# A change to a kernel

A Trainium2 kernel in Tile. Each change is traced through the code before it is run; then its result is given, and at the end why.

## The inputs

From the reference program:

~~~python
D_MODEL = 1024
BATCH = 1
SEQ = 1024
DEPTH = 1
PLE_DIM = 256
ATTN_HEADS = 8
ATTN_KV_HEADS = 2
ATTN_HEAD_DIM = 64
ATTN_GROUPS = ATTN_HEADS // ATTN_KV_HEADS
WINDOW = 128
ATTN_BLOCK = 128
ROPE_THETA = 10000.0
DN_HEADS = 4
DN_HEAD_DIM = 128
DN_CONV = 4
DN_CHUNK = 64
D_FF = 4 * D_MODEL
EPS = 1e-6
ATTN_Q = ATTN_HEADS * ATTN_HEAD_DIM
ATTN_KV = ATTN_KV_HEADS * ATTN_HEAD_DIM
DN_W = DN_HEADS * DN_HEAD_DIM
MIX_WIDTH = ATTN_Q + DN_W
SPLIT_SIZES = (ATTN_Q, ATTN_KV, ATTN_KV, DN_W, DN_W, DN_W, DN_W, DN_HEADS, DN_HEADS)
D_IN = sum(SPLIT_SIZES)
CONV_CH = 3 * DN_W
CHUNK = 64
N_META = 16
Q_BLOCK = 128
CONV_W = 256
CONV_K = 3
MLA_HEADS = 8
QK_NOPE = 64
QK_ROPE = 32
QK_HEAD = QK_NOPE + QK_ROPE
V_HEAD = 64
MLA_W = MLA_HEADS * V_HEAD
Q_RANK = 256
KV_RANK = 128
RET_HEADS = 4
RET_HEAD = 64
RET_W = RET_HEADS * RET_HEAD
D_MIX = CONV_W + MLA_W + RET_W
IN_SPLITS = (CONV_W, CONV_W, CONV_W, CONV_W, Q_RANK, KV_RANK, QK_ROPE, MLA_W, RET_W, RET_W, RET_W, RET_W)
def setup_inputs(seed=0):
    out = dict(first_inputs(seed))
    for name, value in second_inputs(seed + 1).items():
        if name != "x":
            out[name + "_2"] = value
    return out
def setup_inputs(seed=0):
    import zlib
    import numpy as np
    out = dict(_drawn_inputs(seed))
    spreads = {}
    factors = {'norm_mix': 3.377,
     'dn_norm': 5.652,
     'sinks': 8.0,
     'norm_mlp': 2.946,
     'norm_ple': 173.474,
     'conv_b_2': 33.397,
     'q_a_norm_2': 8.0,
     'kv_a_norm_2': 8.0,
     'q_norm_2': 8.0,
     'k_norm_2': 8.0,
     'ret_norm_2': 14.861}
    for name, (base, spread) in spreads.items():
        noise = np.random.default_rng([zlib.crc32(name.encode()), seed]).standard_normal(out[name].shape)
        drawn = base * np.exp(spread * noise) if base else spread * noise
        out[name] = __import__('jax').numpy.asarray(drawn.astype(out[name].dtype))
    for name, factor in factors.items():
        out[name] = (out[name] * factor).astype(out[name].dtype)
    return out
~~~

## The kernel

This version passes the check below. Parts that the changes do not touch are left out, as marked.

~~~python
import math
from contextlib import ExitStack
import numpy as np
import concourse.bass as bass
import concourse.tile as tile
from concourse import mybir
from concourse._compat import with_exitstack
F32 = mybir.dt.float32
F32R = mybir.dt.float32r
I32 = mybir.dt.int32
AF = mybir.ActivationFunctionType
ALU = mybir.AluOpType
AX = mybir.AxisListType
P = 128
D = 1024
NT = 1024
HT = 512
# ... lines 18 to 24 stand in the diff
HOLD1 = 4.0
HOLD2 = 2.0
WAIT0 = 8.0
NEG = -1e30
MAGIC = float(0x5F3759DF)
LOG1P = [2.0 / (2 * i + 1) for i in range(9)]
RET_G = [1.0 - 2.0 ** (-5 - h) for h in range(4)]
VEC = {}
CON = {}
def _cols(table, spec):
    at = 0
# ... lines 36 to 54 left out
def two_blocks_kernel(ctx: ExitStack, tc: tile.TileContext, a: dict, out: bass.AP):
    nc = tc.nc
    V, S, G, T = nc.vector, nc.scalar, nc.gpsimd, nc.tensor
    PS = bass.MemoryType.PSUM
# ... lines 59 to 66 left out
    def merge(*streams):
        live = [[g, w, 0.0, 0.0, None] for g, w in streams]
        while live:
            for s in live:
                if s[4] and s[4]():
                    s[4] = None
                    s[2] = max(s[2], s[1] * min([o[2] / o[1] for o in live if not o[4] and o is not s] or [0.0]))
            free = [s for s in live if not s[4] and s[3] <= clock[0]]
            if not free:
                s = min([s for s in live if not s[4]], key=lambda s: s[3])
                yield s[3] - clock[0]
                free = [s]
            s = min(free, key=lambda s: s[2] / s[1])
            at = clock[0]
            try:
                wait = next(s[0])
            except StopIteration:
                live.remove(s)
                continue
            s[2] += clock[0] - at
            s[3] = clock[0]
            if callable(wait):
                s[4] = wait
            elif isinstance(wait, tuple):
                s[1], s[2] = wait[0], s[2] * wait[0] / s[1]
            else:
                s[3] += wait or 0.0
            yield
    def weave(*streams):
        for _ in merge(*streams):
            pass
# ... lines 98 to 102 left out
    wp = ctx.enter_context(tc.tile_pool(name="wp", bufs=2))
    xp = ctx.enter_context(tc.tile_pool(name="xp", bufs=8))
    sm = ctx.enter_context(tc.tile_pool(name="sm", bufs=4))
    bks = ctx.enter_context(ExitStack())
    mx = bks.enter_context(tc.tile_pool(name="mx", bufs=2, space=PS))
    de = bks.enter_context(tc.tile_pool(name="de", bufs=2, space=PS))
    bk = bks.enter_context(tc.tile_pool(name="bk", bufs=4, space=PS))
# ... lines 110 to 126 left out
    def rsqrt(x, n, pool=None, rows=P):
# ... lines 128 to 133 left out
        for _ in range(3):
# ... lines 135 to 138 left out
    def bank(pool, tag, bufs):
        return lambda shape, name: pool.tile(shape, F32, tag=tag, name=name, bufs=bufs)
# ... lines 141 to 146 left out
        raw = wp.tile([P, n], F32, tag="raw", name="raw", padded_shape=[P, 1024], bufs=3)
        nc.sync.dma_start(raw, src)
        if dst is None:
            hi = wp.tile([P, n], F32R, tag="whi", name="whi", padded_shape=[P, 1024])
# ... lines 151 to 161 left out
    def new_x(pool=None):
        pool = pool or xp
        return ([pool.tile([P, HT], F32R, tag="xh", name="xh", bufs=8) for _ in range(KT)],
                [pool.tile([P, HT], F32R, tag="xl", name="xl", bufs=8) for _ in range(KT)])
    def load_x(src, x_pool, pool, tag, order=range(KT)):
        x = new_x(x_pool)
        for k in order:
            ld = pool.tile([P, HT], F32, tag=tag, name="ld", bufs=2)
            nc.sync.dma_start(ld, src[:, k, :])
            split(x[0][k], x[1][k], ld)
        return x
    def project_fm(src, x, emit, bank):
        hi, lo, raw = load_w(src, 1024)
        ps = bank([P, HT], "ps_fm")
# ... lines 176 to 178 left out
        emit(ps, raw)
    def project_steps(src, x, emit, bank):
        hi, lo, raw = load_w(src, 1024)
        ps = bank([P, HT], "ps_fm")
# ... lines 183 to 187 left out
        emit(ps, raw)
    def project_tm(srcs, n, x, emit, bank, order=(0, 1, 2, 3)):
        ps = [bank([P, n], "ps_tm") for _ in range(4)]
        for i in order:
            hi, lo, raw = load_w(srcs[i], 2 * n)
            for t in range(4):
                ts_ = slice(t * 128, t * 128 + 128)
                for kk in range(2):
                    k = 2 * i + kk
                    c = slice(kk * n, kk * n + n)
                    first, last = i == order[0] and kk == 0, i == order[3] and kk == 1
                    mm(ps[t], x[0][k][:, ts_], hi[:, c], first, False)
                    mm(ps[t], x[0][k][:, ts_], lo[:, c], False, False)
                    mm(ps[t], x[1][k][:, ts_], hi[:, c], False, last)
        for t in range(4):
            emit(t, ps[t])
    def norm(pool, h, gain, bank, dest=None, plain=None):
        acc = pool.tile([P, HT], F32, tag="n_acc", name="n_acc", bufs=1)
        for k in range(KT):
            if k == 0:
                S.activation(acc, h[:, 0, :], AF.Square)
                continue
            sq = pool.tile([P, HT], F32, tag="n_sq", name="n_sq", bufs=2)
            S.activation(sq, h[:, k, :], AF.Square)
            V.tensor_tensor(acc, acc, sq, op=ALU.add)
        yield 4.0
        ss = bank([P, 4], "n_ss")
# ... lines 215 to 220 left out
        rb = bank([P, HT], "n_rb")
        for t in range(4):
            mm(rb[:, t * 128:t * 128 + 128], r[:, t:t + 1].to_broadcast([P, P]), ident, True, True)
        for k in range(KT):
# ... lines 225 to 229 left out
            split(dest[0][k], dest[1][k], u)
        yield 12.0 if plain is None else 6.0
    def split(hi, lo, x):
        S.activation(hi, x, AF.Copy)
        V.tensor_tensor(lo, x, hi.bitcast(F32), op=ALU.subtract)
    def out_mlp(half, h, yp, bank):
        yx = load_x(y_d[half], xp, yp, "rsq")
# ... lines 237 to 239 left out
        for f in range(8):
            project_fm(a["w_o"][f], yx,
                       lambda ps, raw, f=f: V.tensor_tensor(h[:, f, :], h[:, f, :], ps, op=ALU.add), bank)
            yield
        m = new_x()
        yield from norm(yp, h, vc("norm_mlp"), bank, dest=m)
        def up(g, ys):
            for i in range(4):
                yh = yp.tile([P, HT], F32R, tag="yh", name="yh", bufs=6)
                yl = yp.tile([P, HT], F32R, tag="yl", name="yl", bufs=6)
                def emit(ps, raw, yh=yh, yl=yl):
# ... lines 251 to 254 left out
                    split(yh, yl, q)
                project_fm(a["w_up"][4 * g + i], m, emit, bank)
                ys.append((yh, yl))
                yield
        def down(g, ys):
            for cb in range(4):
                hi, lo, _ = load_w(a["w_down"][g, cb], 1024)
                for f2 in range(2):
                    ps = bank([P, HT], "ps_dn")
# ... lines 264 to 269 left out
        prev = []
        yield from up(0, prev)
        for g in range(8):
            nxt = []
            if g < 7:
                yield from up(g + 1, nxt)
            yield from down(g, prev)
            prev = nxt
    def gate_final(half, h, gp, x_pool, bank):
        t0 = half * HT
        pT = [gp.tile([P, 2, HT], F32R, tag=f"pT{i}", name="pT") for i in range(2)]
        for t in range(4):
            pt_ = gp.tile([P, 256], F32, tag="p_in", name="p_in", bufs=1)
            nc.sync.dma_start(pt_, a["p"][t0 + t * 128:t0 + t * 128 + 128, :])
            pp = bank([P, 2, P], "p_pp")
            for k in range(2):
                trans(pp[:, k, :], pt_[:, k * 128:k * 128 + 128], ident)
            split(pT[0][:, :, t * 128:t * 128 + 128], pT[1][:, :, t * 128:t * 128 + 128], pp)
        yield
        gx = new_x(x_pool)
        yield from norm(gp, h, vc("norm_ple"), bank, dest=gx)
        for f in range(8):
            wph, wpl, _ = load_w(a["w_pp"][f], 256)
            pl = bank([P, HT], "ple_ps")
# ... lines 294 to 298 left out
            def emit(ps, raw):
# ... lines 300 to 303 left out
            project_fm(a["w_pg"][f], gx, emit, bank)
            yield
        yield from norm(gp, h, vc("norm_final"), bank, plain=h)
        u = new_x(x_pool)
        yield from norm(gp, h, vc("ln_w_2"), bank, dest=u)
# ... lines 309 to 311 left out
        for t in range(4 * half):
            for n in range(2):
                xo = gp.tile([P, HT], F32, tag="x_out", name="x_out", bufs=2)
                pp = bank([P, HT], "xo_pp")
# ... lines 316 to 322 left out
    with ExitStack() as c1:
        md = c1.enter_context(tc.tile_pool(name="md", bufs=1))
        c1a = ctx.enter_context(ExitStack())
        m1 = c1a.enter_context(tc.tile_pool(name="m1", bufs=1))
        c1p = m1.tile([P, NC1], F32, name="con1")
# ... lines 328 to 331 left out
        kT = m1.tile([P, 5 * P], F32, name="kT")
        halo = m1.tile([P, 12, 3], F32, name="halo")
        sink8 = m1.tile([P, 8], F32, name="sink8")
        V.tensor_scalar(sink8, vc("sinks"), 8.0, None, op0=ALU.mult)
        nea = md.tile([P, 4], F32, name="nea")
        S.activation(nea, vc("a_log"), AF.Exp)
        V.tensor_scalar(nea, nea, -1.0, None, op0=ALU.mult)
        l_d = [dr.tile([4, P, 4, P], F32, name=f"l_d{i}") for i in range(2)]
        t_d = [dr.tile([4, P, 4, P], F32, name=f"t_d{i}") for i in range(2)]
        zero = m1.tile([P, 4, P], F32, tag="a_y", name="zero")
        G.memset(zero, 0.0)
        for i in range(2):
            for c in range(4):
                G.dma_start(t_d[i][c], zero)
# ... lines 346 to 351 stand in the diff
            tmp = m1.tile([P, 10, 32], F32, tag="a_y", name="a_tmp")
            v3 = qkv[:, 0:640].rearrange("p (h d) -> p h d", d=64)
            r3 = rt.rearrange("p (h d) -> p h d", d=64)
            cs = bh(k1("cosA")[:, tg * 32:tg * 32 + 32], 10)
            sn = bh(k1("sinA")[:, tg * 32:tg * 32 + 32], 10)
            t1, t2, o1, o2 = v3[:, :, 0:32], v3[:, :, 32:64], r3[:, :, 0:32], r3[:, :, 32:64]
            G.tensor_tensor(o1, t1, cs, op=ALU.mult)
            G.tensor_tensor(tmp, t2, sn, op=ALU.mult)
            G.tensor_tensor(o1, o1, tmp, op=ALU.subtract)
            G.tensor_tensor(o2, t2, cs, op=ALU.mult)
            G.tensor_tensor(tmp, t1, sn, op=ALU.mult)
            G.tensor_tensor(o2, o2, tmp, op=ALU.add)
            return rt
        def attention_scores(half, t, qkv, rt, out_):
            tg = half * 4 + t
            vt = m1.tile([P, 2, 2, 64], F32R, tag="a_v", name="a_v", bufs=3)
            vhl[tg] = vt
            for g in range(2):
                src = qkv[:, 640 + 64 * g:704 + 64 * g]
                split(vt[:, g, g, :], vt[:, g, 1 - g, :], src)
            pq = mx.tile([P, HT], F32, tag="mx", name="a_pq")
            for j in range(4):
                trans(pq[:, j * 128:j * 128 + 128], rt[:, j * 128:j * 128 + 128], ident)
            pk = mx.tile([P, P], F32, tag="mx", name="a_pk")
            trans(pk, rt[:, 512:640], ident)
            qT = m1.tile([P, HT], F32, tag="a_qT", name="a_qT", bufs=2)
# ... lines 378 to 382 left out
            mxs = m1.tile([P, 8], F32, tag="a_mx", name="a_mx", bufs=2)
            den = m1.tile([P, 8], F32, tag="a_den", name="a_den", bufs=2)
            pr = {}
            for jp in range(2):
                sc = [mx.tile([P, 2, 256], F32, tag="mx", name="a_sc") for _ in range(2)]
                for jj in range(2):
                    j = 2 * jp + jj
                    for g in range(2):
                        rows = slice(64 * g, 64 * g + 64)
# ... lines 392 to 398 stand in the diff
                        V.tensor_tensor_reduce(
                            out=s[:, jj, lo_:], in0=sc[g][:, jj, lo_:], in1=k1("maskA")[:, lo_:], scale=1.0,
                            scalar=sink8[:, i:i + 1], op0=ALU.add, op1=ALU.max, accum_out=mxs[:, i:i + 1])
                    i0 = 4 * g + 2 * jp
                    V.tensor_scalar(mxs[:, i0:i0 + 2], mxs[:, i0:i0 + 2], -0.125, None, op0=ALU.mult)
                    for i in (i0, i0 + 1):
                        S.activation(pr[i][:, lo_:], pr[i][:, lo_:], AF.Exp, bias=mxs[:, i:i + 1],
                                     scale=0.125, accum_out=den[:, i:i + 1])
                yield
            es = m1.tile([P, 8], F32, tag="a_es", name="a_es", bufs=2)
# ... lines 409 to 414 left out
            out_.append(pr)
        def attention_values(half, t, pr):
            tg = half * 4 + t
            y32 = m1.tile([P, HT], F32, tag="a_y", name="a_y")
            tmp2 = m1.tile([P, HT], F32, tag="a_rt", name="a_y2", bufs=2)
            for g in range(2):
                parts = []
                for kb in range(2):
                    if kb == 0 and tg == 0:
                        continue
                    pp = mx.tile([P, HT], F32, tag="mx", name="a_pp")
                    for j in range(4):
                        trans(pp[:, j * 128:j * 128 + 128], pr[4 * g + j][:, kb * 128:kb * 128 + 128], ident)
                    ph = m1.tile([P, HT], F32R, tag="a_ph", name="a_ph", bufs=2)
                    pl = m1.tile([P, HT], F32R, tag="a_pl", name="a_pl", bufs=2)
                    split(ph, pl, pp)
                    parts += [(vhl[tg - 1 + kb][:, g].rearrange("p a d -> p (a d)"), ph),
                              (vhl[tg - 1 + kb][:, g].rearrange("p a d -> p (a d)"), pl)]
                po = mx.tile([P, HT], F32, tag="mx", name="a_po")
                for n, (l, r) in enumerate(parts):
                    mm(po, l, r, n == 0, n == len(parts) - 1)
                own, oth = slice(64 * g, 64 * g + 64), slice(64 - 64 * g, 128 - 64 * g)
                S.activation(tmp2[own], po[oth], AF.Copy)
                V.tensor_tensor(y32[own], po[own], tmp2[own], op=ALU.add)
                yield
            G.dma_start(y_d[half][:, 0:4, t * 128:t * 128 + 128], y32.rearrange("p (j q) -> p j q", j=4))
# ... lines 441 to 479 left out
        def conv_silu(half, f, ps, gt):
            acc = m1.tile([P, HT], F32, tag="c_a", name="c_a", bufs=3)
            th = m1.tile([P, HT], F32, tag="c_t", name="c_t", bufs=3)
# ... lines 483 to 494 left out
            if f < 8:
                S.activation(acc, th, AF.Square)
                def sums():
                    ps_ = bk.tile([P, 4], F32, tag="bk", name="c_ss")
                    for t in range(4):
                        mm(ps_[:, t:t + 1], acc[:, t * 128:t * 128 + 128], ones[:, 0:1], True, True)
                    V.tensor_copy(gt["ss"][:, f // 4, :, f % 4], ps_)
                late.append(sums)
        def delta_scales(gt):
            ss = gt["ss"].rearrange("p n c h -> p (n c h)")
# ... lines 505 to 510 left out
            V.tensor_tensor(vbf, sk, gt["beta"], op=ALU.mult)
            V.scalar_tensor_tensor(cc, vbf, -1.0, sk, op0=ALU.mult, op1=ALU.mult)
            V.tensor_scalar(vbf, vbf, 0.5, None, op0=ALU.mult)
            V.tensor_tensor(nce, cc, gt["eg"], op=ALU.mult)
            gt.update(sq=sq, cc=cc, nce=nce, vbf=vbf)
# ... lines 516 to 519 left out
        def delta_pre(half, c, gt):
            v4 = lambda x: x.rearrange("p (h d) -> p h d", h=4)
            qT, kT2 = load_qk(half, c)
            e = md.tile([P, 4, P], F32, tag="d_e", name="d_e", bufs=2)
            G.dma_start(e, gt["gct"][4 * c:4 * c + 4, :].unsqueeze(0).to_broadcast([P, 4, P]))
            for h in range(4):
                S.activation(e[:, h, :], e[:, h, :], AF.Abs, bias=gt["gc"][:, 4 * c + h:4 * c + h + 1], scale=-1.0)
            S.activation(e, e, AF.Exp, scale=-1.0)
            e1 = md.tile([P, 4, P], F32, tag="d_e1", name="d_e1")
            G.tensor_tensor(e1, e, bh(tril, 4), op=ALU.mult)
            G.tensor_tensor(e, e, bh(triu, 4), op=ALU.mult)
            pkk = de.tile([P, 4, P], F32, tag="de", name="d_pkk")
            pkq = de.tile([P, 4, P], F32, tag="de", name="d_pkq")
            for h in range(4):
                mm(pkk[:, h, :], kT2[:, h, :], kT2[:, h, :], True, True)
            for h in range(4):
                mm(pkq[:, h, :], kT2[:, h, :], qT[:, h, :], True, True)
            L = md.tile([P, 4, P], F32, tag="d_L", name="d_L", bufs=4)
            for h in range(4):
                V.scalar_tensor_tensor(L[:, h, :], pkk[:, h, :], gt["cc"][:, 4 * c + h:4 * c + h + 1], e1[:, h, :],
                                       op0=ALU.mult, op1=ALU.mult)
            G.dma_start(l_d[half][c], L)
            at = md.tile([P, HT], F32, tag="d_at", name="d_at", bufs=4)
            V.tensor_tensor(v4(at), pkq, e, op=ALU.mult)
            return dict(at=at, L=L)
        def delta_solve(half, pre):
            xt = md.tile([64, 32, 32], F32, tag="d_qk", name="f_x", bufs=2)
            tm = md.tile([64, HT], F32, tag="d_e1", name="f_t")
            def diag(m, b):
                return m[32 * b:32 * b + 32, :, 32 * b:32 * b + 32].rearrange("r h c -> h r c")
            for c in range(4):
                for b in range(4):
                    G.dma_start(xt[16 * c + 4 * b:16 * c + 4 * b + 4], diag(l_d[half][c], b))
            for j in range(1, 31):
                n = 31 - j
                tv = tm[:, 0:n * j].rearrange("p (a b) -> p a b", b=j)
                V.tensor_tensor(tv, xt[:, j + 1:, j:j + 1].to_broadcast([64, n, j]),
                                xt[:, j:j + 1, 0:j].to_broadcast([64, n, j]), op=ALU.mult)
                V.tensor_tensor(xt[:, j + 1:, 0:j], xt[:, j + 1:, 0:j], tv, op=ALU.add)
            V.memset(xt.rearrange("p r c -> p (r c)")[:, 0:1024:33], 1.0)
            for c in range(4):
                for b in range(4):
                    G.dma_start(diag(t_d[half][c], b), xt[16 * c + 4 * b:16 * c + 4 * b + 4])
            for c in range(4):
                dd = md.tile([P, 4, P], F32, tag="d_dd", name="d_dd", bufs=2)
                G.dma_start(dd, t_d[half][c])
                dt = md.tile([P, 4, P], F32, tag="d_dt", name="d_dt")
                V.transpose(dt.rearrange("p h c -> p (h c)"), dd.rearrange("p h c -> p (h c)"))
                Lo = pre[c]["L"]
                for b in range(4):
                    bs = slice(32 * b, 32 * b + 32)
                    G.memset(Lo[bs, :, bs], 0.0)
                def four(l, r, name):
                    p_ = de.tile([P, 4, P], F32, tag="de", name=name)
                    for h in range(4):
                        mm(p_[:, h, :], l[:, h, :], r[:, h, :], True, True)
                    return p_
                pn = four(dt, Lo, "s_pn")
                pnt = four(Lo, dt, "s_pnt")
                N = md.tile([P, 4, P], F32, tag="s_N", name="s_N")
                S.activation(N, pn, AF.Copy)
                y = md.tile([P, 4, P], F32, tag="s_y", name="s_y", bufs=2)
                V.tensor_tensor(y, pnt, bh(ident, 4), op=ALU.add)
                for _ in range(2):
                    py = four(N, y, "s_py")
                    y = md.tile([P, 4, P], F32, tag="s_y", name="s_y", bufs=2)
                    V.tensor_tensor(y, py, bh(ident, 4), op=ALU.add)
                pt = four(dd, y, "s_pt")
                S.activation(Lo, pt, AF.Copy)
                pre[c]["tt"] = Lo
        def delta_kv(half, c, gt, pr):
            v4 = lambda x: x.rearrange("p (h d) -> p h d", h=4)
            i4 = slice(4 * c, 4 * c + 4)
            qT, kT2 = load_qk(half, c)
            vT = md.tile([P, 4, P], F32, tag="d_e", name="d_v", bufs=2)
            G.dma_start(vT, qkv_d[half][:, 8:12, c * 128:c * 128 + 128])
            pk = de.tile([P, 4, P], F32, tag="de", name="d_pk")
            for h in range(4):
                trans(pk[:, h, :], kT2[:, h, :], ident)
            kd = md.tile([P, HT], F32, tag="d_kd", name="d_kd", bufs=2)
            V.tensor_tensor(v4(kd), pk, bc(gt["kdf"][:, i4], 128), op=ALU.mult)
            pv = de.tile([P, 4, P], F32, tag="de", name="d_pv")
# ... lines 602 to 604 left out
            V.tensor_tensor(v4(vb), pv, bc(gt["vbf"][:, i4], 128), op=ALU.mult)
            pr.update(qT=qT, kT2=kT2, kd=kd, vb=vb, sq=gt["sq"][:, i4], nce=gt["nce"][:, i4])
        def delta_scan(half, c, gt, pr, gz):
# ... lines 608 to 633 left out
            else:
                for h in range(4):
                    V.scalar_tensor_tensor(S1[:, hs[h]], S0[:, hs[h]], gt["egl"][:, 4 * c + h:4 * c + h + 1], pst[:, hs[h]],
# ... lines 637 to 644 left out
            else:
# ... lines 646 to 648 left out
                V.tensor_tensor(v4(o), v4(pqs), bc(gt["eg"][:, i4], 128), op=ALU.mult)
# ... lines 650 to 667 left out
        def gate_z(ps):
            th = m1.tile([P, HT], F32, tag="c_t", name="z_t", bufs=3)
            S.activation(th, ps, AF.Tanh, scale=0.5)
            gz = md.tile([P, HT], F32, tag="z_g", name="z_g", bufs=4)
            V.scalar_tensor_tensor(gz, th, 1.0, ps, op0=ALU.add, op1=ALU.mult)
            V.scalar_tensor_tensor(gz.rearrange("p (h d) -> p h d", h=4), gz.rearrange("p (h d) -> p h d", h=4), 0.5,
                                   bh(vc("dn_norm"), 4), op0=ALU.mult, op1=ALU.mult)
            return gz
        def project1(half):
            t0 = half * HT
# ... lines 678 to 685 stand in the diff
                        nc.sync.dma_start(xs[i][n], a["x"][t0 + t * 128:t0 + t * 128 + 128, n * HT:n * HT + HT])
                        sq = m1.tile([P, HT], F32, tag="c_t", name="x_sq", bufs=3)
                        S.activation(sq, xs[i][n], AF.Square, accum_out=ms[:, t, n:n + 1])
                cs = slice(tp * 256, tp * 256 + 256)
                for kq in range(4):
                    pp = bk.tile([P, 2, 2, P], F32, tag="bk", name="x_pp")
                    for kk in range(2):
                        k = 2 * kq + kk
                        for i in range(2):
                            trans(pp[:, kk, i, :], xs[i][k // 4][:, (k % 4) * 128:(k % 4) * 128 + 128], ident)
                        (S.copy if kk else V.tensor_copy)(xr[k][:, cs], pp[:, kk].rearrange("p t q -> p (t q)"))
            r4 = m1.tile([P, 4], F32, tag="x_ms", name="x_ms", bufs=2)
            V.tensor_tensor(r4, ms[:, :, 0], ms[:, :, 1], op=ALU.add)
            V.tensor_scalar(r4, r4, 1.0 / D, EPS, op0=ALU.mult, op1=ALU.add)
            r = rsqrt(r4, 4)
            rb = bk.tile([P, HT], F32, tag="bk", name="x_rb")
            for t in range(4):
                mm(rb[:, t * 128:t * 128 + 128], r[:, t:t + 1].to_broadcast([P, P]), ident, True, True)
            u = new_x()
            for k in range(KT):
                xk = xr[k]
                nc.sync.dma_start(x_d[half][:, k, :], xk)
                uk = m1.tile([P, HT], F32, tag="c_t", name="x_u", bufs=3)
                V.scalar_tensor_tensor(uk, rb, vc("norm_mix")[:, k:k + 1], xk, op0=ALU.mult, op1=ALU.mult)
                split(u[0][k], u[1][k], uk)
            qkv = [m1.tile([P, 776], F32, tag="qkv", name="qkv", bufs=4) for _ in range(4)]
            for g in range(2):
                def emit(t, ps, g=g):
                    (V.tensor_copy if g else S.copy)(qkv[t][:, 388 * g:388 * g + 388], ps)
                project_tm([a["w_at"][g, i] for i in range(4)], 388, u, emit, bank(bk, "bk", 4))
            ba = m1.tile([P, 4, 8], F32, tag="ba", name="ba", bufs=2)
            for t in range(4):
# ... lines 718 to 732 stand in the diff
                    project_fm(a["w_dn"][f], u, lambda ps, raw, f=f: conv_silu(half, f, ps, gt), bank(bk, "bk", 4))
                    if len(late) > 1:
                        late.pop(0)()
            for fn in late:
                fn()
            late.clear()
# ... lines 739 to 745 stand in the diff
            delta_solve(half, pre)
            for c in range(2):
                delta_kv(half, c, gt, pre[c])
            for c in range(4):
# ... lines 750 to 758 stand in the diff
        ha, ha_end = pool_at("ha", "right")
        h0 = ha.tile([P, KT, HT], F32, name="h0")
        for _ in out_mlp(0, h0, yp, bank(bk, "bk", 4)):
            pass
    bks.close()
    pm, _ = pool_at("pm")
    con2 = pm.tile([P, NC2], F32, name="con2")
    nc.scalar.dma_start(con2, a["con2"])
    def k2(name, rows=P):
# ... lines 768 to 789 left out
    def meta_norm(tp, b):
        xm = [tp.tile([16, HT], F32, tag="x_out", name="xm", bufs=2) for _ in range(2)]
        ss = tp.tile([P, 2], F32, name="m_ss")[:16]
# ... lines 793 to 798 left out
        r = rsqrt(ss[:, 0:1], 1, tp, rows=16)
# ... lines 800 to 805 left out
    def meta_product(p_, raw, m, cols=slice(0, 16)):
        for k in range(KT):
            mm(p_, raw[:, k * m:k * m + m], um[:, k, cols], k == 0, k == KT - 1)
    def latents(half, u, st, lt, b):
        cT = [st.tile([P, 3, HT], F32R, name=f"cT{i}") for i in range(2)]
        sqs = []
        for n in range(3):
            gn = vc("lat_g")[:, n:n + 1]
            def emit(ps, raw):
                sq = st.tile([P, HT], F32, tag="kn", name="l_sq", bufs=2)
                S.activation(sq, ps, AF.Square)
                sqs.append(sq)
# ... lines 818 to 821 left out
                if n == 2 and half == 0:
                    pc = b([P, 16], "pc")
                    meta_product(pc, raw, 128)
                    ck = st.tile([P, 2, 16], F32, name="ckm")
                    ckm = [st.tile([P, 16], F32R, name=f"ckm{i}") for i in range(2)]
                    S.activation(ck[:, 0, :], pc, AF.Square)
                    V.tensor_scalar(ck[:, 1, :], pc, gn, None, op0=ALU.mult)
                    split(ckm[0], ckm[1], ck[:, 1, :])
                    lt["ckm"], lt["sqm"] = ckm, ck[:, 0, :]
            project_fm(a["w_lat"][n], u, emit, b)
            yield
        w64 = st.tile([P, KT, 64], F32R, tag="sq", name="w64")
        raw = load_w(a["w_kr"], 256, (w64[:, :, 0:32], w64[:, :, 32:64]), "p (k c) -> p k c")[2]
# ... lines 835 to 838 left out
        kf = st.tile([64, HT + 16], F32, tag="sq", name="kf")
# ... lines 840 to 852 left out
        ms = st.tile([P, 9], F32, name="l_ms")
# ... lines 854 to 860 left out
        lt["r"] = rsqrt(ms, 9, st)
# ... lines 862 to 866 left out
        kr = st.tile([P, 5, 5, 32], F32, name="kr")
# ... lines 868 to 873 left out
        skr = st.tile([P, 5], F32, name="skr")
# ... lines 875 to 885 left out
    def kv_tile(st, rows, ck, rkv, kr, skr, vdram, kcol, b1, b2):
        kv = [b1([P, 4, P], "kv_ps")[:rows] for _ in range(2)]
# ... lines 888 to 893 left out
        vdst = st.tile([P, 8, 64], F32, tag="kv_v", name="kv_v")[:rows]
        kn = st.tile([P, 8, 96], F32, tag="kn", name="kv_kn", bufs=2)[:rows]
# ... lines 896 to 899 left out
        sq = st.tile([P, 8, 96], F32, tag="sq", name="kv_sq")[:rows, :, 0:64]
        ss = st.tile([P, 8], F32, tag="ss", name="kv_ss", bufs=2)[:rows]
# ... lines 902 to 904 left out
        r = rsqrt(ss, 8, st, rows=rows)
        V.tensor_tensor(kn[:, :, 0:64], kn[:, :, 0:64], bc(r, 64), op=ALU.mult)
        G.tensor_tensor(kn[:, :, 64:96], bh(kr, 8), bc(r, 32), op=ALU.mult)
        def turn():
            kT = st.tile([96, 8, P], F32, tag="kT", name="kv_kT")[:, :, :rows]
# ... lines 910 to 916 left out
    def q_tile(st, half, t, cT, rq, b1, b2):
        tg = half * 4 + t
        ts_ = slice(t * 128, t * 128 + 128)
        pq = [b1([P, 4, 96], "q_ps") for _ in range(2)]
# ... lines 921 to 927 left out
        qn = st.tile([P, 8, 96], F32, tag="kn", name="q_n", bufs=2)
        for n in range(2):
            S.activation(qn[:, 4 * n:4 * n + 4, :], pq[n], AF.Copy, scale=rq)
        ss = st.tile([P, 8], F32, tag="ss", name="q_ss", bufs=2)
        sq = st.tile([P, 8, 96], F32, tag="sq", name="q_sq")
# ... lines 933 to 935 left out
        r = rsqrt(ss, 8, st)
        qr = st.tile([P, 2, 8, 32], F32, tag="kv_v", name="q_r")
# ... lines 938 to 941 left out
        def turn():
            qT = st.tile([96, 8, P], F32, tag="kT", name="q_T")
# ... lines 944 to 951 left out
    def heads(half, u, side, b, b1, b2):
        st, st_end = pool_at(f"st{half}", side)
        lt = {}
        yield from latents(half, u, st, lt, b)
        yield from mla_gates(half, u, st, b)
        turn = None
        for name, n in (("w_ukv", 512), ("w_uq", 768)):
            for i in range(2):
                lt_w[i] = st.tile([P, 1536], F32R, tag=f"lw{i}", name="lw")
# ... lines 961 to 964 left out
            if name == "w_ukv" and half == 0:
                tiles.append((kv_tile, (st, 16, lt["ckm"], lt["r"][:16, 8:9], lt["kr"][:16, 4, :], lt["skr"][:16, 4:5],
                                        vm_d.rearrange("h p d -> p h d"), 0, b1, b2)))
            for t in range(4):
                tg = half * 4 + t
                if name == "w_ukv":
                    ck = [c[:, 2, t * 128:t * 128 + 128] for c in lt["cT"]]
                    tiles.append((kv_tile, (st, P, ck, lt["r"][:, 4 + t:5 + t], lt["kr"][:, t, :], lt["skr"][:, t:t + 1],
                                            v_d[:, :, tg, :].rearrange("h p d -> p h d"), 16 + tg * 128, b1, b2)))
                else:
                    tiles.append((q_tile, (st, half, t, lt["cT"], lt["r"][:, t:t + 1], b1, b2)))
            for fn, args in tiles:
                nxt = fn(*args)
# ... lines 978 to 981 left out
                turn = nxt
# ... lines 983 to 986 left out
    def mla_gates(half, u, st, b):
        for f in range(4):
            def emit(ps, raw):
                th = st.tile([P, HT], F32, tag="kn", name="mz_t", bufs=2)
# ... lines 991 to 993 left out
            yield from project_steps(a["w_f2"][8 + f], u, emit, b)
            yield
    def conv_mixer(half, u, m2, b):
        for f in range(2):
# ... lines 998 to 1026 left out
            for i, emit in ((0, emit_x), (2, emit_c), (1, emit_b), (3, emit_z)):
                yield from project_steps(a["w_f2"][2 * i + f], u, emit, b)
                yield
    def retention(half, u, rp, b, b1):
# ... lines 1031 to 1039 left out
        for n in range(8):
            def emit(ps, raw):
# ... lines 1042 to 1052 left out
            got = []
            yield from project_steps(a["w_ret"][n], u, lambda ps, raw: got.append(emit(ps, raw)), b)
            x = got[0]
# ... lines 1056 to 1061 left out
            elif n < 6:
# ... lines 1063 to 1109 left out
        for t in range(4):
            ts_ = slice(t * 128, t * 128 + 128)
            sc = rp.tile([P, 2, 2, P], F32, tag="r_sc", name="r_sc", bufs=2)
            ps = [b1([P, 2, P], "r_psc") for _ in range(2)]
# ... lines 1114 to 1121 left out
            px = [b1([P, 2, 64], "r_px") for _ in range(2)]
# ... lines 1123 to 1158 left out
    def mla_scores(am, job, bs):
        half, pr_, qh, kh = job["half"], job["pr"], job["qh"], job["kh"]
        parts = job["parts"] = {}
        for i in range(2):
# ... lines 1163 to 1171 left out
            for ci, (s, e) in enumerate(cuts):
# ... lines 1173 to 1180 left out
                prs.append(pr)
# ... lines 1182 to 1198 left out
    def mla_values(am, job, bt):
        tg, pr_, parts, po = job["half"] * 4 + 2 * job["pr"], job["pr"], job["parts"], job["po"]
        tiles = [-1, tg + 1] + list(range(tg + 1))
# ... lines 1202 to 1210 left out
        for g0 in range(0, len(tiles), 2):
# ... lines 1212 to 1214 left out
            for n, kt in enumerate(tiles[g0:g0 + 2]):
# ... lines 1216 to 1220 left out
                split(hi[:rows, n, i0 * 128:], lo[:rows, n, i0 * 128:], pp[:rows, n, i0 * 128:])
                ph[kt] = (hi[:rows, n, i0 * 128:], lo[:rows, n, i0 * 128:], i0)
            yield
            if g0 >= LAG:
                for _ in range(2):
# ... lines 1226 to 1233 left out
    def mla(half, am, bs, bt, bo):
        nv = 4 * half + 4
        nk = 16 + HT * (half + 1)
        prev = None
        def finish(job):
            yield from mla_values(am, job, bt)
# ... lines 1240 to 1249 left out
        for h in range(8):
# ... lines 1251 to 1267 left out
            split(vh[:, 0:nv, e, :], vh[:, 0:nv, 1 - e, :], vr[:, 0:nv, :])
            split(vmh[:, e, :], vmh[:, 1 - e, :], vr[0:16, nv, :])
            po = None
            for pr_ in range(2):
                job = dict(half=half, h=h, pr=pr_, qh=qh, kh=kh, vh=vh, vmh=vmh, o32=o32, tmp=tmp, mz=mz)
                streams = [(mla_scores(am, job, bs), 1.0)]
                if prev is not None:
                    streams.append((finish(prev), 1.0))
                yield from merge(*streams)
# ... lines 1277 to 1279 left out
                prev = job
        yield from finish(prev)
        yield
    def out_fm(half, pool, b):
        t0 = half * HT
        yx = load_x(y2_d[half], None, pool, "r_x")
        yield
        for f in range(8):
            xr = pool.tile([P, HT], F32, tag="r_sc", name="xr", bufs=2)
            nc.sync.dma_start(xr, x1_d[half][:, f, :])
            yield from project_steps(a["w_of"][f], yx, lambda ps, raw: V.tensor_tensor(xr, xr, ps, op=ALU.add), b)
# ... lines 1291 to 1298 left out
    def out_tm(half, pool, b):
        t0 = half * HT
        yx = load_x(y2_d[half], None, pool, "r_x", (0, 1, 6, 7, 2, 3, 4, 5))
        for g in range(2):
            gs = slice(g * 512, g * 512 + 512)
            xr = [pool.tile([P, 2, HT], F32, tag=tag, name="xr") for tag in (("r_zg", "r_v"), ("r_kd", "r_o"))[g]]
            for n in range(2):
                nc.sync.dma_start(xr[n], x1_d[half][n * 256:n * 256 + 256, gs].rearrange("(t p) c -> p t c", p=128))
            def emit(t, ps):
                x = xr[t // 2][:, t % 2, :]
                V.tensor_tensor(x, x, ps, op=ALU.add)
                nc.sync.dma_start(out[t0 + t * 128:t0 + t * 128 + 128, gs], x)
            project_tm([a["w_out"][g, i] for i in range(4)], 512, yx, emit, b, (0, 3, 1, 2))
    b2p = bks.enter_context(tc.tile_pool(name="b2p", bufs=1, space=PS))
    bulk, sidb, mxb, pob = (bank(b2p, *tb) for tb in (("bk", NBK), ("sb", 2), ("mx", 2), ("po", 4 - NBK)))
    flags = {}
    pools = {}
    def first_half():
        xs, xs_end = pool_at("xs")
        gp, gp_end = pool_at("gp0")
        meta_norm(gp, mxb)
        yield
        yield from gate_final(0, h0, gp, xs, sidb)
        gp_end()
        ha_end()
        yield from heads(0, ux[0], None, sidb, mxb, mxb)
        rp, rp_end = pool_at("rt0")
        yield from conv_mixer(0, ux[0], rp, sidb)
        yield from retention(0, ux[0], rp, sidb, mxb)
        rp_end()
        xs_end()
        flags["xs"] = True
        am, am_end = pool_at("am0")
        yield from mla(0, am, mxb, sidb, pob)
# ... lines 1333 to 1335 left out
    def second_half():
        h1 = hb.tile([P, KT, HT], F32, name="h1")
        yield from out_mlp(1, h1, yp, bulk)
        yp_end()
        gp, gp_end = pool_at("gp1", "right")
        yield from gate_final(1, h1, gp, None, bulk)
        gp_end()
        hb_end()
        pools["bp"] = pool_at("bp", "right")[0]
        yield lambda: "xs" in flags
        yield from heads(1, ux[1], "right", bulk, bulk, bulk)
        yield lambda: "mla0" in flags
        am = pool_at("am", "right")[0]
        yield from mla(1, am, mxb, sidb, pob)
    def fill():
        yield lambda: "bp" in pools
        bp = pools["bp"]
        yield from retention(1, ux[1], bp, bulk, bulk)
        yield from conv_mixer(1, ux[1], bp, bulk)
        yield lambda: "mla0" in flags
        yield (W3,)
        yield from out_fm(0, bp, bulk)
    nth = [0]
    def mxsb(shape, name):
        nth[0] += 1
        return (mxb, sidb)[nth[0] % 2](shape, name)
    weave((second_half(), 1.0), (first_half(), W1), (fill(), W2))
    out_tm(1, pools["bp"], mxsb)
def _fm(w):
    k, n = w.shape
    return np.ascontiguousarray(w.reshape(k // 128, 128, n // 128, 128).transpose(2, 1, 0, 3)).reshape(n // 128, 128, k)
def _tm(w, n):
    g = w.shape[1] // n
    return np.ascontiguousarray(w.reshape(4, 2, 128, g, n).transpose(3, 0, 2, 1, 4)).reshape(g, 4, 128, 2 * n)
def _pc(v):
    return np.ascontiguousarray(v.reshape(-1, 128).T)
def _rows(v):
    return np.broadcast_to(v[None, :], (128, v.shape[0]))
def _rope(pos, dim):
    inv = (1.0 / (np.float32(10000.0) ** (np.arange(0, dim, 2, dtype=np.float32) / np.float32(dim)))).astype(np.float32)
# ... lines 1376 to 1379 left out
def _constants():
# ... lines 1381 to 1388 left out
    for h in (0, 2, 1, 3):
        m = np.float64(RET_G[h]) ** np.abs(c - p)
        retm.append(np.where(p // 64 <= c // 64, m, 0.0) * 0.125)
# ... lines 1392 to 1399 left out
    ct, st = cr.T[i % 32], sr.T[i % 32] * sgn
    rtab = np.stack([np.stack([t[:, 16 + 512 * h:528 + 512 * h] for t in (ct, st)], axis=1) for h in range(2)])
# ... lines 1402 to 1406 left out
    c2 = np.concatenate([rgq[:, [0, 2, 1, 3]], rgk, rgm, rgs, _tiles(cm[16:]), _tiles(sm[16:]), head(cm), head(sm),
                         perm, ct[:, :16], st[:, :16]], axis=1).astype(f)
    return c0, c1, c2, np.concatenate(retm, axis=1).astype(f), rtab.astype(f)
def _arrays(i):
# ... lines 1411 to 1413 left out
    at = np.concatenate([q, w[:, 512:768], w[:, 2816:2824]], axis=1)
# ... lines 1415 to 1438 left out
    arrays = {
        "x": i["x"][0], "p": i["p"][0, 0], "meta": i["meta_tokens_2"],
        "w_at": _tm(at, 388), "w_dn": _fm(w[:, 768:2304]), "w_dz": _tm(w[:, 2304:2816], 512)[0],
# ... lines 1442 to 1444 left out
        "w_f2": _fm(np.concatenate([w2[:, 0:1024], w2[:, 1440:1952]], axis=1)), "w_ret": _fm(ret), "w_out": _tm(i["w_out_2"][0], 512), "w_of": _fm(i["w_out_2"][0]),
# ... lines 1446 to 1461 left out
def kernel(**inputs):
    from concourse.bass_utils import run_bass_kernel_spmd as run
# ... lines 1464 to 1467 left out
~~~

## The check

Each version is built for the chip and then run in the instruction-level simulator with its race detector on. The run must end, and the outputs must be finite and agree with the reference within bounds. A version can fail by a data race, a semaphore race, a deadlock, NaN or inf, wrong values, a read of memory that it has not written, or a refusal by the build. The simulator fills memory that was never written with NaN and refuses most reads of bytes that still belong to an earlier tile. Tile gives a tile its slot at its first write; tiles of one tag take their slots in the order in which the code first writes them, while other ready work may be reordered; a deadlock over slots is found when the kernel is built.

## Change 1, to the kernel above

~~~diff
--- before.py
+++ after.py
@@ -18,7 +18,10 @@
 KT = 8
 EPS = 1e-6
 LAG = 4
+XB = 4
+AB = 4
 W1 = 0.4
+ORDER = "p0 a0 d0 p1 a1 d1".split()
 NBK = 3
 W2 = 0.5
 W3 = 1.0
@@ -346,6 +349,7 @@
         vhl = {}
         late = []
         state = {"S": None}
+        got1 = {}
         def attention_rope(half, t, qkv):
             tg = half * 4 + t
             rt = m1.tile([P, 640], F32, tag="a_rt", name="a_rt", bufs=2)
@@ -392,7 +396,7 @@
                         mm(sc[g][:, jj, lo_:], qT[rows, j * 128:j * 128 + 128],
                            kT[rows, t * 128 + lo_:t * 128 + 256], True, True)
                 for g in range(2):
-                    s = m1.tile([P, 2, 256], F32, tag="a_pr", name="a_pr", bufs=8)
+                    s = m1.tile([P, 2, 256], F32, tag="a_pr", name="a_pr", bufs=AB)
                     for jj in range(2):
                         i = 4 * g + 2 * jp + jj
                         pr[i] = s[:, jj, :]
@@ -678,8 +682,8 @@
             xr = [xp.tile([P, HT], F32, tag="xl", name="x_raw", bufs=8) for _ in range(KT)]
             ms = m1.tile([P, 4, 2], F32, tag="x_ss", name="x_ss", bufs=2)
             for tp in range(2):
-                tag = ("x_in", "a_pr")[tp]
-                xs = [[m1.tile([P, HT], F32, tag=tag, name="x_in", bufs=4 if tp == 0 else 8) for _ in range(2)] for _ in range(2)]
+                tag = "x_in"
+                xs = [[m1.tile([P, HT], F32, tag=tag, name="x_in", bufs=XB) for _ in range(2)] for _ in range(2)]
                 for i in range(2):
                     t = 2 * tp + i
                     for n in range(2):
@@ -718,15 +722,6 @@
                 G.tensor_copy(ba[:, t, :], qkv[t][:, 768:776])
             gt = gates(half, ba)
             gt["ss"] = md.tile([P, 2, 4, 4], F32, tag="d_ss", name="d_ss", bufs=2)
-            rt = attention_rope(half, 0, qkv[0])
-            prev = None
-            for t in range(4):
-                nxt = attention_rope(half, t + 1, qkv[t + 1]) if t < 3 else None
-                got = []
-                weave((attention_scores(half, t, qkv[t], rt, got), 1.0),
-                      *([(attention_values(half, t - 1, prev), 1.0)] if t else []))
-                rt, prev = nxt, got[0]
-            weave((attention_values(half, 3, prev), 1.0))
             for hh in range(4):
                 for w_ in range(3):
                     f = 4 * w_ + hh
@@ -739,7 +734,17 @@
             gzs = {}
             project_tm([a["w_dz"][i] for i in range(4)], 512, u, lambda t, ps: gzs.__setitem__(t, gate_z(ps)),
                        bank(bk, "bk", 4))
-            return gt, gzs
+            return gt, gzs, qkv
+        def attention(half, qkv):
+            rt = attention_rope(half, 0, qkv[0])
+            prev = None
+            for t in range(4):
+                nxt = attention_rope(half, t + 1, qkv[t + 1]) if t < 3 else None
+                got = []
+                weave((attention_scores(half, t, qkv[t], rt, got), 1.0),
+                      *([(attention_values(half, t - 1, prev), 1.0)] if t else []))
+                rt, prev = nxt, got[0]
+            weave((attention_values(half, 3, prev), 1.0))
         def delta(half, gt, gzs):
             delta_scales(gt)
             pre = [delta_pre(half, c, gt) for c in range(4)]
@@ -750,9 +755,14 @@
                 delta_scan(half, c, gt, pre[c], gzs[c])
                 if c < 2:
                     delta_kv(half, c + 2, gt, pre[c + 2])
-        for half in range(2):
-            gt, gzs = project1(half)
-            delta(half, gt, gzs)
+        for st in ORDER:
+            half = int(st[1])
+            if st[0] == "p":
+                got1[half] = project1(half)
+            elif st[0] == "d":
+                delta(half, *got1[half][:2])
+            else:
+                attention(half, got1[half][2])
         c1a.close()
         hb, hb_end = pool_at("hb", "right")
         yp, yp_end = pool_at("yp", "right")
~~~

### Trace

1. The hunks in order.
 - Constants: `XB = 4`, `AB = 4` and `ORDER` are added.
 - `got1 = {}` is a Python dictionary.
 - `a_pr`, the SBUF tag for the score tiles, goes from `bufs=8` to `bufs=AB`, that is 4.
 - In `project1`, both `tp` trips now use tag `x_in` with 4 buffers. Before, `tp == 1` borrowed the 8 slots of `a_pr`.
 - The attention loop leaves `project1`, which now returns `gt, gzs, qkv`.
 - A new `attention(half, qkv)` holds the same loop.
 - The driver runs p0 a0 d0 p1 a1 d1.

2. Names and arguments. `got1[half][:2]` gives `gt, gzs`, matching `delta(half, gt, gzs)`. `got1[half][2]` is the list of four `qkv` tiles. Each half's p step runs before its a and d steps, and `int(st[1])` gives 0 or 1. The inner `st` does not collide with `heads`, which makes its own. Every name is bound before use.

3. Is `x_in` safe with four slots for both trips? Trip `tp = 0` first-writes four tiles of `[128, 512]` fp32 by DMA. They are read by the Square activations and the transposes. Trip `tp = 1` needs the same four slots. All readers of the first four are traced before it, and their `bk` banks drain through `(S.copy if kk else V.tensor_copy)(xr[k][:, cs], ...)`, which does not need the next `x_in` tile. The DMAs wait and then proceed: less overlap, no cycle. For half 1 the readers of half 0 are also earlier.

4. Do the moved blocks hold tiles too long? The `qkv` tag has `bufs=4` and exactly four tiles per half. They now live through the convolution and `w_dz` projections, and are read by a0 before p1 writes four more. Those projections use `c_a`, `c_t`, `z_g` and `bk`, not `qkv`, so nothing waits for a fifth tile. `z_g` has four slots for four `gzs` tiles, held over attention, which allocates none of that tag.

5. Does attention lose an input by moving? stands as: It reads `qkv`, `vhl`, `kT`, `sink8` and constants such as the `k1` tables and `ident`. All but `qkv` are attention's own state or set before the driver, and a0 still precedes a1. `y_d` channels 0:4 are still written before `out_mlp`. `late` is cleared inside `project1`. Order-wise the move holds.

6. Space: `a_pr` tiles are 2·256·4 = 2048 bytes per partition, so four fewer slots free 8192 bytes. `x_in` stays at four, and no tile is added. There is no growth.

7. How many `a_pr` tiles are live at once? `attention_scores` makes one per (jp, g), so four per t. Name those of t=0 A0 (jp0,g0), A1 (jp0,g1), A2 (jp1,g0), A3 (jp1,g1). They fill all four slots. They are stored as `pr[i] = s[:, jj, :]` and read by `trans(..., pr[4 * g + j][...], ident)` in `attention_values`. That call for t=0 is woven with the scores of t=1. Before the change, 8 slots held exactly two sets of four. Now the scores of t=1 need A0's slot while A0's readers lie in the other woven stream.

8. Which stream is traced first at t=1? `merge` starts both streams with s[2] = 0.0 and picks `min(free, key=lambda s: s[2] / s[1])`. On a tie `min` returns the first, which is `attention_scores(half, 1, ...)`. It runs to its first yield. The first printed yield closes the jp = 0 trip. Lines 378 to 382 are left out. They have to evacuate `pq` to `qT`, evacuate `pk` to `kT`, and define `lo_`; whether a yield also stands there cannot be seen.

9. Trace that chunk on the printed yields. The `mx` tag in PSUM has two buffers.
 - `a_pq` and `a_pk` take both and are evacuated.
 - `sc = [mx.tile(...) for _ in range(2)]`: the matmuls write sc0 and sc1, taking both banks.
 - For g = 0 the new `a_pr` tile B0 is first written by `V.tensor_tensor_reduce(out=s[:, jj, lo_:], in0=sc[g]...)`. It is the fifth of its tag, so it needs a slot, and A0 to A3 are all still to be read by `attention_values(half, 0, ...)`.
 - sc0 and sc1 are released only after those reduces have read them.

10. Can the values stream run ahead to free A0? Its first work is `pp = mx.tile([P, HT], F32, tag="mx", name="a_pp")` followed by transposes into it. This tile comes after sc0 and sc1 in the order of first writes of tag `mx`, so it needs one of their banks. The chain closes on itself: `a_pp` waits for sc0 or sc1; sc0 and sc1 wait for the reduces into B0 and B1; B0 waits for A0; A0 waits for the transposes into `a_pp`. Reordering of ready work does not help, because none of the four is ready. With 8 slots, B0 took a fifth slot at once, which is what kept the earlier version free of this ring.

11. What if the unseen lines hold a yield before the jp loop? Then values g = 0 could be traced before sc0 and sc1. B0 gets A0's slot. B1 needs A1, which is read by values g = 1. sc0's bank is free after its reduce, so `a_pp`, then `a_po`, could pass through that single bank if values g = 1 is traced before the jp = 1 scores. If jp = 1 came first, it would take sc0's bank and ask for sc1's, and the ring would close again. That escape needs both an unseen yield and a favourable `clock`.

12. Does another tag form a ring? `a_rt`: rt2 takes rt0's slot, and `a_y2` takes rt1's after the transposes of `scores(1)`, which are traced first. `a_v` with 3 buffers holds t-2, t-1 and t: the values of t-1 read `vhl[tg - 2]` and `vhl[tg - 1]`, while the scores of t write `vhl[tg]`. Three suffice.

13. Forecast. The move and the `x_in` change look sound. The fault met first is the ring at t=1 between the four `a_pr` slots and the two `mx` banks, found while slots are given out at build time. On the printed yields it is certain on every schedule. The remaining doubt is a yield in lines 378 to 382.

Verdict before the run: it deadlocks (chance of passing: 24 in 100).

### Result

The version deadlocked.

~~~text
DeadlockException: Deadlock detected!
Tile a_v_1613 (needed by I-1614, InstActivation from kernel.py::236) is waiting for a slot of tag 'a_v' (without tag= or offset=, a tile's tag is its name) of pool 'm1' (bufs=3); all of that tag's slots are held by a_v_1315, a_v_1389, a_v_1494.
Tile a_pr_1412 (needed by I-1413, InstCustomDveAnt from kernel.py::403) is waiting for a slot of tag 'a_pr' (without tag= or offset=, a tile's tag is its name) of pool 'm1' (bufs=4); all of that tag's slots are held by a_pr_1338, a_pr_1344, a_pr_1356, a_pr_1362.
Tile a_pp_1426 (needed by I-1427, InstMatmult from kernel.py::69) is waiting for a slot of tag 'mx' of pool 'mx' (bufs=2); all of that tag's slots are held by a_sc_1406, a_sc_1407.
Tile qkv_2711 (needed by I-2839, InstTensorCopy from kernel.py::718) is waiting for a slot of tag 'qkv' (without tag= or offset=, a tile's tag is its name) of pool 'm1' (bufs=4); all of that tag's slots are held by qkv_2708, qkv_2709, qkv_2710, qkv_298.
Tile whi_2906 (needed by I-2908, InstActivation from kernel.py::158) is waiting for a slot of tag 'whi' (without tag= or offset=, a tile's tag is its name) of pool 'wp' (bufs=2); all of that tag's slots are held by whi_2846, whi_2876.
Tile ps_tm_2843 (needed by I-2868, InstMatmult from kernel.py::66) is waiting for a slot of tag 'bk' of pool 'bk' (bufs=4); all of that tag's slots are held by ps_tm_2715, ps_tm_2840, ps_tm_2841, ps_tm_2842.
Tile raw_3064 (needed by I-3065, InstDMACopy from kernel.py::151) is waiting for a slot of tag 'raw' (without tag= or offset=, a tile's tag is its name) of pool 'wp' (bufs=3); all of that tag's slots are held by raw_2904, raw_2934, raw_3020.
If the tiles on a line above must be live at the same time, raise bufs= for their tag or give some of them another tag.
  line 1475, in kernel: nc = build(arrays)
  line 1469, in build: with tile.TileContext(nc) as tc:
~~~

## Trying a fix

Step 10 found this ring: `a_pr_1412` wants a slot held by `a_pr_1338` to `a_pr_1362`, while `a_pp_1426`, on the way to freeing one, wants a bank held by `a_sc_1406` or `a_sc_1407`. `AB = 4` set it off; two overlapping sets need eight slots.

~~~diff
--- before.py
+++ after.py
@@ -20,5 +20,5 @@
 LAG = 4
 XB = 4
-AB = 4
+AB = 8
 W1 = 0.4
 ORDER = "p0 a0 d0 p1 a1 d1".split()
~~~

Eight slots hold the four score tiles of t and the four of t - 1, so the reduces no longer wait for the values stream and the `mx` banks drain. The 8192 bytes per partition given back return the tag to its earlier size, which fitted. The separate attention step, `ORDER` and the four shared `x_in` slots stay. The remaining risk is a second ring from the moved attention that the first one hid, which looks unlikely. Chance of passing: 91 in 100.

The patched version passed the check.

The run confirms that the build completes and the check passes; it was not run on a chip. The patch cures the fault and gives up only the cut of `a_pr`, 8192 bytes per partition. "two overlapping sets need eight slots" is too strong: eight hold both sets whole, but no run tried five to seven. Tracing the values of t - 1 before the scores of t would keep four slots of `a_pr` and lose that overlap, but it is not enough alone. `a_y2` shares the two slots of `a_rt` with the `rt` of t and of t + 1. It would wait for the scores of t to read theirs, while the two `a_po` tiles that wait for `a_y2` hold both `mx` banks. `a_rt` could get a third slot, or `a_y2` a tag of its own, or the rope of t + 1 could be traced after those values; no run tried any of these.

## Why change 1 failed

The rule comes from the message and the stated slot rule: a tile waits for a slot of its tag until a holder is released. Two woven streams therefore stop when the producer, while it waits for a slot, holds the banks that the consumer needs in order to release one.

On a chip. The build stops while the instructions are being ordered, so no program exists and nothing reaches a chip.

The trace in hindsight. The forecast was right. Steps 7 to 10 decided it: four live tiles, two `mx` banks, scores traced first.

Step 11 is false where it says "B1 needs A1, which is read by values g = 1". Values for g=0 read `pr[0]` to `pr[3]`, which lie in A0 and A2, so two slots come free and B1 can take A2's. Both `mx` banks of the jp = 0 scores would then be released, so it is also false that jp = 1 would find sc1's bank still held. With jp = 1 traced first, the ring would close elsewhere: its scores would take both banks and wait for A1 and A3, which values g = 1 free only through a bank.

That step also rested on a possible yield in left-out lines. The failing run settles the doubt: the four `a_pr` slots are still all held by the tiles of t = 0, `a_pr_1338` to `a_pr_1362`, though values g = 0 would have freed two of them, and the numbers of the waiting score tile and of the two bank holders all precede that of the waiting `a_pp`, so values did not run ahead. Step 3's view that four `x_in` slots suffice is supported by the patched version, which keeps `XB = 4`.

To carry over. When a change lowers `bufs` of a tag, count the tiles of the previous set that are still unread together with those that a producer stream writes before the consumer of that set is traced. Then check whether that consumer needs a slot, here a PSUM bank, which the blocked producer already holds.
